# A change to a kernel

A Trainium2 kernel in raw Bass. Each change is traced through the code before it is run; then its result is given, and at the end why.

## The inputs

From the reference program:

~~~python
D_MODEL = 1024
BATCH = 1
SEQ = 512
DEPTH = 1
HEAD_DIM = 64
FOX_HEADS = 4
FOX_W = FOX_HEADS * HEAD_DIM
CONV_W = 256
CONV_K = 3
MLSTM_HEADS = 4
MLSTM_W = MLSTM_HEADS * HEAD_DIM
MLSTM_CHUNK = 64
SWA_Q_HEADS = 8
SWA_KV_HEADS = 2
SWA_W = SWA_Q_HEADS * HEAD_DIM
SWA_KV_W = SWA_KV_HEADS * HEAD_DIM
WINDOW = 128
Q_BLOCK = 128
REL_BUCKETS = 32
REL_MAX_DIST = 128
N_BRANCH = 4
D_FF = -(-8 * D_MODEL // (3 * 256)) * 256
EPS = 1e-6
SPLIT_SIZES = (FOX_W, FOX_W, FOX_W, FOX_HEADS,
               CONV_W, CONV_W, CONV_W,
               MLSTM_W, MLSTM_W, MLSTM_W, MLSTM_HEADS, MLSTM_HEADS, MLSTM_W,
               SWA_W, SWA_KV_W, SWA_KV_W,
               N_BRANCH * D_MODEL)
IN_COLS = sum(SPLIT_SIZES)
N_MIXERS = 3
N_LAYERS_NSA = len(range(0, DEPTH, N_MIXERS))
N_LAYERS_GDN = len(range(1, DEPTH, N_MIXERS))
N_LAYERS_DIFF = len(range(2, DEPTH, N_MIXERS))
NSA_HEADS = 16
NSA_GROUPS = 4
NSA_HPG = NSA_HEADS // NSA_GROUPS
CMP_BLOCK = 32
CMP_STRIDE = 16
def setup_inputs(seed=0):
    out = dict(first_inputs(seed))
    for name, value in second_inputs(seed + 1).items():
        if name != "x":
            out[name + "_2"] = value
    return out
def setup_inputs(seed=0):
    import zlib
    import numpy as np
    out = dict(_drawn_inputs(seed))
    spreads = {}
    factors = {'fox_q_gain': 6.518,
     'fox_k_gain': 6.408,
     'mlstm_i_bias': 64.0,
     'mlstm_h_gain': 3.758,
     'swa_q_gain': 8.0,
     'swa_k_gain': 8.0,
     'swa_sinks': 8.0,
     'mem_norm_w_2': 8.0,
     'final_norm_w_2': 8.124,
     'norm_mix_w_2': 8.0,
     'norm_cross_w_2': 8.0,
     'norm_ffn_w_2': 4.981,
     'nsa_pe_k_2': 8.0,
     'nsa_pe_v_2': 8.0}
    for name, (base, spread) in spreads.items():
        noise = np.random.default_rng([zlib.crc32(name.encode()), seed]).standard_normal(out[name].shape)
        drawn = base * np.exp(spread * noise) if base else spread * noise
        out[name] = __import__('jax').numpy.asarray(drawn.astype(out[name].dtype))
    for name, factor in factors.items():
        out[name] = (out[name] * factor).astype(out[name].dtype)
    return out
~~~

## The kernel

This version passes the check below. Parts that the changes do not touch are left out, as marked.

~~~python
from contextlib import ExitStack
import numpy as np
import concourse.bass as bass
from concourse import mybir
F32 = mybir.dt.float32
F32R = mybir.dt.float32r
ALU = mybir.AluOpType
ACT = mybir.ActivationFunctionType
AXX = mybir.AxisListType.X
P = 128
S = 512
D = 1024
NT = S // P
ND = D // P
BANK = 512
# ... lines 16 to 26 left out
FG = NF // 2
# ... lines 28 to 34 left out
MEM = 256
CA_H, CA_D = 4, 256
RING = 6
SPLIT = 4
HELD = 3
PLAIN = 2
# ... lines 41 to 104 left out
class Chain:
    def __init__(self, eng, sem):
        self.eng, self.sem, self.n = eng, sem, 0
    def __call__(self, ins):
        self.n += 1
        ins.then_inc(self.sem, 1)
        self.eng.wait_ge(self.sem, self.n)
def build(nc, w, out):
    ctx = ExitStack()
    with ctx:
# ... lines 115 to 153 left out
        u_high, u_low, u_low_v, u_used, u_sums, lifted, first_out, combined = (
            sem(k) for k in ("u_high", "u_low", "u_low_v", "u_used", "u_sums", "lifted", "first_out", "combined"))
        stored = sem("stored")
# ... lines 157 to 166 left out
        def weight_plan():
# ... lines 168 to 194 left out
            for half in range(2):
                cols('nsa_w_out_2', half * BANK, BANK)
            for d in range(ND):
                cols('ca_wkv_2', d * P)
            for half in range(2):
                cols('ca_wkv_2', D + half * BANK, BANK)
            for d in range(ND):
                cols('ca_wq_2', d * P)
            for half in range(2):
                cols('ca_wo_2', half * BANK, BANK)
            for f0 in range(0, NF, FG):
# ... lines 206 to 210 left out
                for half in range(2):
                    cols('ffn_w_down_2', half * BANK, BANK, f0, FG)
# ... lines 213 to 241 left out
        def wait_loaded(eng, n):
            eng.wait_ge(w_ready[n % RING], 16 * (n // RING + 1))
# ... lines 244 to 253 left out
        def split_high(a, end):
            while state["high"] < min(end, len(plan)):
                n = state["high"]
                wait_loaded(a, n)
                if n in freed:
                    a.wait_ge(u_used, freed[n])
# ... lines 260 to 263 left out
        def split_low(g, end):
            while state["low"] < min(end, len(plan)):
                n = state["low"]
                g.wait_ge(w_hi, plain_no[n] + 1)
                nc.gpsimd.tensor_tensor(tile_view(w_low, n, SPLIT), tile_view(ring, n, RING),
                                        tile_view(w_high, n, SPLIT), ALU.subtract).then_inc(w_lo, 1)
                state["low"] += 1
# ... lines 271 to 274 left out
        def product(ps, stationary, moving, first, last):
            (sh, sl), (mh, ml_) = stationary, moving
            nc.tensor.matmul(ps, lhsT=sh, rhs=mh, start=first, stop=False)
            nc.tensor.matmul(ps, lhsT=sh, rhs=ml_, start=False, stop=False)
            return nc.tensor.matmul(ps, lhsT=sl, rhs=mh, start=False, stop=last)
# ... lines 280 to 283 left out
        def scaled(vector, dst, src, by):
            if vector:
                return nc.vector.tensor_scalar(dst, src, by, None, ALU.mult)
            return nc.scalar.activation(dst, src, ACT.Copy, scale=by)
        x_in = [sem(f"x_in{t}") for t in range(NT)]
        class NormTiles:
            def __init__(self, name, sc, src, gain, dst, halves, banks=(0, 1, 2, 3), h=None, gain_buf=None):
# ... lines 291 to 294 left out
                (self.gain_in, self.squared, self.biased, self.rooted, self.scaled, self.turned, self.high, self.low,
                 self.chain) = (sem(f"{name}_{s}", sc) for s in
                                ("gain_in", "squared", "biased", "rooted", "scaled", "turned", "high", "low", "chain"))
# ... lines 298 to 308 left out
            def bias(self, v, tiles):
                v.wait_ge(self.squared, tiles)
                nc.vector.tensor_scalar(stat[:, 12:12 + tiles], stat[:, 0:tiles], 1.0 / D, EPS,
                                        ALU.mult, ALU.add).then_inc(self.biased, 1)
            def root(self, a, t):
# ... lines 314 to 317 left out
                nc.scalar.activation(stat[:, 8 + t:9 + t], stat[:, 4 + t:5 + t], ACT.Sqrt, bias=bias,
                                     scale=1.0 / D).then_inc(self.rooted, 1)
            def scale(self, v, t):
                if t == 0 and self.weight is not None:
                    v.wait_ge(self.gain_in, 16)
                elif t == 0:
                    v.wait_ge(self.gain_in, 1)
                v.wait_ge(self.rooted, t + 1)
                nc.vector.reciprocal(stat[:, 16 + t:17 + t], stat[:, 8 + t:9 + t]).then_inc(self.chain, 1)
                v.wait_ge(self.chain, t + 1)
                for c in range(2):
                    cut = slice(c * BANK, (c + 1) * BANK)
                    to = self.src[:, t, cut] if self.dst is None else self.h[:, t % 2, cut]
                    nc.vector.scalar_tensor_tensor(to, self.src[:, t, cut], stat[:, 16 + t:17 + t], self.gain[:, cut],
                                                   ALU.mult, ALU.mult).then_inc(self.scaled, 1)
            def turn(self, pe, t):
                for c in range(2):
                    pe.wait_ge(self.scaled, 2 * t + c + 1)
# ... lines 336 to 342 left out
            def _parts(self, t, c):
                cut, four = slice(t * P, (t + 1) * P), slice(4 * c, 4 * c + 4)
                return (self.banks[2 * (t % 2) + c].rearrange("p (d s) -> p d s", s=P),
                        self.dst[0][:, four, cut], self.dst[1][:, four, cut])
# ... lines 347 to 356 left out
        class MemoryNorm:
            def __init__(self, sc, mem, trash, gain):
                self.mem, self.trash, self.gain = mem, trash, gain
                (self.mem_in, self.squared, self.rooted, self.scaled, self.turned, self.high, self.low, self.chain) = (
                    sem(f"memn_{s}", sc) for s in
                    ("in", "squared", "rooted", "scaled", "turned", "high", "low", "chain"))
            def turn(self, pe, t):
                pe.wait_ge(self.scaled, t + 1)
# ... lines 365 to 370 left out
        def memory_norm(block, m, vacant):
# ... lines 372 to 377 left out
            def _(a):
# ... lines 379 to 383 left out
                nc.scalar.activation(stat[:, 122:124], stat[:, 120:122], ACT.Sqrt, bias=eps,
                                     scale=1.0 / D).then_inc(m.rooted, 1)
            @block.vector
            def _(v):
# ... lines 388 to 390 left out
                for t in range(2):
                    nc.vector.scalar_tensor_tensor(m.mem[:, t, :], m.mem[:, t, :], stat[:, 124 + t:125 + t], m.gain[:, :],
                                                   ALU.mult, ALU.mult).then_inc(m.scaled, 1)
        class MemorySplit:
            def __init__(self, m, high, low):
                self.m, self.high_to, self.low_to = m, high, low
            def parts(self, u):
                t, c = u // 2, u % 2
                cut, four = slice(t * P, (t + 1) * P), slice(4 * c, 4 * c + 4)
                return (bank[u].rearrange("p (d s) -> p d s", s=P), self.high_to[:, four, cut], self.low_to[:, four, cut])
# ... lines 401 to 412 left out
        def token_stage(block, name, actT, kt, chunks, evac, engines, tiles=NT, norm_gain=None, norm_dst=None,
# ... lines 414 to 421 left out
            with ExitStack() as sc:
                out_v, out_a, chain, tile_done = (sem(f"{name}_{k}", sc) for k in ("outv", "outa", "chain", "tile"))
                norm = NormTiles(f"{name}n", sc, x, norm_gain, norm_dst, True,
                                 banks[len(chunks) % 2], *norm_bufs) if norm_gain is not None else None
                store = norm is not None and norm_dst is None
                @block.tensor
                def _(pe):
                    for c, (n0, per, width, wname) in enumerate(slots):
# ... lines 430 to 436 left out
                        def products(s, kk, wh, wl, t):
                            k = s * (1024 // width) + kk
                            tok_ = slice(t * P, (t + 1) * P)
# ... lines 440 to 445 left out
                        held = min(HELD, per) if norm is not None and c == len(slots) - 1 else 0
# ... lines 447 to 458 left out
                        for t in range(tiles if held else 0):
# ... lines 460 to 467 left out
                            if t >= 1 and not store:
# ... lines 469 to 472 left out
                                norm.turn(pe, t - 1)
                        if held and not store and last_turn:
                            norm.turn(pe, tiles - 1)
                def empty(eng, vector):
                    link = Chain(eng, chain) if vector else None
                    for c, (n0, per, width, _) in enumerate(slots):
                        last = norm is not None and c == len(slots) - 1
                        if not vector:
                            split_high(eng, n0 + per + SPLIT - 1)
                        if not last:
                            eng.wait_ge(w_used, n0 + per)
                        for t in range(tiles):
                            if last and t < tiles - 1:
                                eng.wait_ge(tile_done, t + 1)
                            elif last:
                                eng.wait_ge(w_used, n0 + per)
                            if engines(c)[t] == vector:
                                evac(c, t, bank[banks[c % 2][t]][:, 0:width], link)\
                                    .then_inc(out_v if vector else out_a, 1)
                            if last:
                                norm.scale(eng, t)
                                if t >= 1 and not store:
                                    norm.low_part(eng, t - 1)
                        if ahead is not None and vector and c == 0:
                            ahead["sums"](eng)
                        if ahead is not None and vector and c == len(slots) - 1:
                            ahead["low_v"](eng)
                        if norm is not None and c == 0:
                            norm.bias(eng, tiles)
                            if between is not None:
                                between["v"](eng)
                    if norm is not None and not store:
                        norm.low_part(eng, tiles - 1)
                @block.vector
                def _(v):
                    empty(v, True)
                @block.scalar
                def _(a):
                    if sum(n_v) < tiles * len(chunks):
                        empty(a, False)
                    if norm is not None:
                        (n0, per, width, _) = slots[-1]
                        split_high(a, n0 + SPLIT)
                        for t in range(tiles):
                            a.wait_ge(out_v, t + 1)
                            norm.square(a, t, 0, BANK)
# ... lines 519 to 521 left out
                        for t in range(tiles):
                            a.wait_ge(out_v, tiles + t + 1)
                            norm.square(a, t, BANK, BANK)
                            norm.root(a, t)
                            if t >= 1 and not store:
                                norm.high_part(a, t - 1)
# ... lines 528 to 532 left out
                        if not store:
                            norm.high_part(a, tiles - 1)
# ... lines 535 to 540 left out
                def _(g):
                    if ahead is not None:
                        split_low(g, n)
                        ahead["low"](g)
                    else:
                        if norm is not None and not store and not filled:
                            split_low(g, n + 2)
                            g.wait_ge(norm.scaled, 2 * tiles)
                        split_low(g, n + SPLIT)
                @block.sync
                def _(sp):
                    if norm is not None:
                        load_weights(sp, slots[-1][0] - RING + 4)
                        sp.wait_ge(w_used, slots[0][0] + 1)
                        norm.load(sp)
                    load_weights(sp, n + SPLIT + filled)
                    if store:
                        ov = out.rearrange("o (t p) d -> p (o t) d", p=P)
                        for t in range(tiles):
                            sp.wait_ge(norm.scaled, 2 * t + 2)
                            sp.dma_start(ov[:, t, :], x[:, t, :]).then_inc(stored, 16)
                        sp.wait_ge(stored, 16 * tiles)
            state["used"] = n
            return out_v, out_a, norm
        def feature_stage(block, name, actT, ncols, tiles, parts, kt=ND, bank0=0, vacant=no_wait, between=no_wait):
            n0 = state["used"]
            with ExitStack() as sc:
                high, low = sem(f"{name}_high", sc), sem(f"{name}_low", sc)
                @block.tensor
                def _(pe):
                    for i, wname in enumerate(tiles):
                        between(pe, i)
                        vacant(pe, i)
                        wh, wl = tile_for(pe, n0 + i, wname)
                        for k in range(kt):
                            mm = product(bank[(bank0 + i) % 8][:, 0:ncols], (wh[:, k, :], wl[:, k, :]),
                                         (actT[0][:, k, 0:ncols], actT[1][:, k, 0:ncols]), k == 0, k == kt - 1)
# ... lines 578 to 592 left out
                def _(g):
                    split_low(g, n0 + len(tiles) + SPLIT)
# ... lines 595 to 602 left out
        def residual_add(c, t, ps, link):
            dst = x[:, t, c * BANK:(c + 1) * BANK]
            return nc.vector.tensor_tensor(dst, dst, ps, ALU.add)
# ... lines 606 to 666 left out
        def part(h):
            return slice(HD * (h % 2), HD * (h % 2) + HD)
        def q_tile(t):
            return slice(t * P, (t + 1) * P)
# ... lines 671 to 745 left out
        turned_qk, qk_v, qk_a, w_high_qk, feat_v, feat_a, convd, conv_high, conv_low = (
            sem(f"a_{k}", mixers) for k in
            ("turned_qk", "qk_v", "qk_a", "w_high_qk", "feat_v", "feat_a", "convd", "conv_high", "conv_low"))
# ... lines 749 to 770 left out
        def evac_chunk(eng, c, t, link):
# ... lines 772 to 779 left out
        def evac_feature(i, vector):
# ... lines 781 to 783 left out
            if i < 8:
                return scaled(True, mqkT[:, i - 6, :], ps, HD ** -0.5) if vector else \
                    nc.scalar.activation(mqkT[:, i - 6, :], ps, ACT.Copy, scale=HD ** -0.5)
# ... lines 787 to 791 left out
        def half(c):
            return [True, False, True, False]
        def by_vector(c):
            return [True] * NT if c in (2, 3) else half(c)
# ... lines 796 to 807 left out
        def _(pe):
            pe.wait_ge(row_in, 16)
            pe.wait_ge(ones_set, 1)
            for i in range(2):
                mm = nc.tensor.matmul(bank[4 + i][:, :], lhsT=ones_row[:, :], rhs=gain_row[:, i * BANK:(i + 1) * BANK],
# ... lines 813 to 968 left out
            def values(p):
                if p >= 1:
                    pe.wait_ge(divided, p)
                for b, unit in enumerate(pairs[p]["units"]):
# ... lines 973 to 975 left out
                    for j, (_, val) in enumerate(keys):
                        cut = slice(j * P, (j + 1) * P)
# ... lines 978 to 1036 left out
        def _(a):
# ... lines 1038 to 1049 left out
            for c in range(n_chunks):
# ... lines 1051 to 1067 left out
                if c == 3:
                    a.wait_ge(summed_qk, 1)
                    nc.scalar.activation(stat[:, 72:144], stat[:, 0:72], ACT.Sqrt, bias=eps, scale=1.0 / HD).then_inc(rooted, 1)
# ... lines 1071 to 1077 left out
            def qk_out(i):
                a.wait_ge(turned_qk, i + 1)
                scaled(False, qkT[:, i, :], bank[5 + i % 3], qk_gain(i)).then_inc(qk_a, 1)
            def window_high(i):
                a.wait_ge(turned_qk, i + 1)
                src, gain = bank[5 + i % 3], qk_gain(i)
                for g in range(2):
                    if i < 8:
                        nc.scalar.activation(wq[4 * g + i - 4][part(g), :], src[part(g), :], ACT.Copy,
                                             scale=gain[part(g), :]).then_inc(w_high_qk, 1)
                    else:
                        for e in range(2):
                            nc.scalar.activation(wk[g][part(e), :], src[part(g), :], ACT.Copy,
                                                 scale=gain[part(g), :]).then_inc(w_high_qk, 1)
# ... lines 1092 to 1112 left out
            for i in range(2):
                a.wait_ge(convd, i + 1)
# ... lines 1115 to 1119 left out
            def merge_part():
                def sum_high(d):
                    a.wait_ge(added, 2 * ND + d + 1)
                    nc.scalar.activation(mT[:, d, :], acc[:, d, :], ACT.Copy, scale=0.5).then_inc(mhigh, 1)
                for u in range(n_units):
# ... lines 1125 to 1136 left out
                    nc.scalar.activation(gate[:, u % 2, :], bank[G0 + u % 2], ACT.Tanh, scale=0.5).then_inc(sig, 1)
# ... lines 1138 to 1179 left out
            nc.scalar.activation(tokv[:, :, 256:512], tokv[:, :, 256:512], ACT.Tanh, scale=0.5).then_inc(sigm, 1)
            merge.upto(after_memory_units + 8)
            a.wait_ge(sums, 1)
            nc.scalar.activation(stat[:, 32:32 + nht], stat[:, 16:16 + nht], ACT.Sqrt, bias=eps,
                                 scale=1.0 / HD).then_inc(root, 1)
            merge.upto(all_slices)
        @block.vector
        def _(v):
# ... lines 1188 to 1204 left out
            for c in range(n_chunks):
# ... lines 1206 to 1211 left out
                if c == 2:
# ... lines 1213 to 1220 left out
                    nc.vector.tensor_reduce(stat[:, mid:end], sqr[:, mid:end, :], AXX, ALU.add).then_inc(summed_qk, 1)
# ... lines 1222 to 1234 left out
            def qk_out(i):
                v.wait_ge(turned_qk, i + 1)
                src, gain = bank[5 + i % 3], qk_gain(i)
                if i == 2:
                    scaled(True, qkT[part(0), i, :], src[part(0), :], gain[part(0), :])
                    scaled(True, fk_odd[0][part(1), :], src[part(1), :], gain[part(1), :]).then_inc(qk_v, 1)
                else:
                    scaled(True, qkT[:, i, :], src, gain).then_inc(qk_v, 1)
# ... lines 1243 to 1267 left out
            def convolve():
# ... lines 1269 to 1272 left out
                for i in range(2):
# ... lines 1274 to 1278 left out
                    nc.vector.tensor_tensor(convT[:, i, :], convT[:, i, :], cx[:, 4 + i, 2:514], ALU.mult).then_inc(convd, 1)
# ... lines 1280 to 1306 left out
            def merge_part():
# ... lines 1308 to 1311 left out
                for u in range(n_units):
# ... lines 1313 to 1320 left out
                    if b == 0:
                        nc.vector.scalar_tensor_tensor(acc[:, d, :], gate[:, u % 2, :], 1.0, bank[B0],
                                                       ALU.add, ALU.mult).then_inc(weighed, 1)
                    else:
                        nc.vector.scalar_tensor_tensor(gate[:, u % 2, :], gate[:, u % 2, :], 1.0, bank[B0],
                                                       ALU.add, ALU.mult).then_inc(weighed, 1)
                        v.wait_ge(weighed, u + 1)
                        nc.vector.tensor_tensor(acc[:, d, :], acc[:, d, :], gate[:, u % 2, :], ALU.add).then_inc(added, 1)
# ... lines 1329 to 1398 left out
            nc.vector.tensor_reduce(stat[:, 16:16 + nht], hq, AXX, ALU.add).then_inc(sums, 1)
# ... lines 1400 to 1415 left out
        def _(g):
# ... lines 1417 to 1432 left out
            for s in range(steps):
                merge.upto(slices_after_step(s - 1))
                p = s - 2
                if p >= 0:
                    g.wait_ge(divided, p + 1)
                    nc.gpsimd.tensor_tensor(pairs[p]["out"], put[:, :, 0:HD], put[:, :, HD:P],
                                            ALU.add).then_inc(collected, 1)
# ... lines 1440 to 1484 left out
        def residual_back(c, t, ps, link):
            if c == 0 and t == 0:
                link.eng.wait_ge(x_back, 16 * NT)
            return residual_add(c, t, ps, link)
        _, _, norm1 = token_stage(block, "wmerge", (mT, mL), ND, [('w_merge_out', BANK)] * 2, residual_back, all_v,
# ... lines 1490 to 1492 left out
        HALF = S // 2
# ... lines 1494 to 1502 left out
        class Seven:
            def __init__(self, sums, spare):
                self.sums, self.spare = sums, spare
            def source(self, r, name):
                n = seven_at[r]
                first, second = tile_view(ring, n, RING), tile_view(ring, n + 1, RING)
                if name == "S3" and self.spare(r) is not None:
                    return bank[self.spare(r)].rearrange("p (k c) -> p k c", c=P)
                return {"A11": first[:, 0:4, :], "A12": first[:, 4:8, :], "A21": second[:, 0:4, :], "A22": second[:, 4:8, :],
# ... lines 1512 to 1517 left out
            def add_first(self, v, r, lifts):
# ... lines 1519 to 1522 left out
                if lifts:
                    v.wait_ge(lifted, lifts)
# ... lines 1525 to 1527 left out
                nc.vector.tensor_tensor(src("S1"), src("A22"), a21, ALU.add).then_inc(u_sums, 1)
            def add_more(self, v, r, lifts):
                src = lambda name: self.source(r, name)
                if r:
                    v.wait_ge(u_low_v, r)
                nc.vector.tensor_tensor(src("S3"), src("A11"), src("S3") if lifts else src("A21"), ALU.subtract).then_inc(u_sums, 1)
                v.wait_ge(u_sums, 4 * r + SUMS["S3"])
                if r:
                    v.wait_ge(u_low, 6 * (r - 1) + LOWS["S2"])
                nc.vector.tensor_tensor(src("S2"), src("A22"), src("S3"), ALU.subtract).then_inc(u_sums, 1)
# ... lines 1538 to 1543 left out
            def high(self, a, r, name):
# ... lines 1545 to 1552 left out
                else:
                    a.wait_ge(u_used, 7 * r + j + 1 - 2 * SPLIT)
# ... lines 1555 to 1560 left out
            def low_by_vector(self, v, r):
                j = OPERANDS.index("S3")
                v.wait_ge(u_high, 7 * r + j + 1)
                nc.vector.tensor_tensor(operand_place(w_low, r, j), self.source(r, "S3"), operand_place(w_high, r, j),
                                        ALU.subtract).then_inc(u_low_v, 1)
# ... lines 1566 to 1572 left out
        def token_half(name):
            i, j = int(name[1]) - 1, int(name[2]) - 1
            return slice(4 * i, 4 * i + 4), slice(HALF * j, HALF * j + HALF)
        def ffn_stage(block, name, gate_w, up_w, actT, bufs, taps, f0, plain, r0, sets, act_bank, ready, vacant, spare_free,
                      halfway=None):
            n0 = state["used"]
            seven, g, sl, val, first, raw_, th, tl, t_raw, t_sum, t_high, t_low = bufs
            act = bank[act_bank]
            def seven_of(f):
                return r0 + f - plain
            def is_seven(f):
                return plain <= f < FG
            def lifts(r):
                ahead_ = FG - PLAIN
                return r + 1 - (r > ahead_) - (r > ahead_ + 2 * FG - PLAIN)
            with ExitStack() as sc:
                silued, acted, copied, tapped, convd_1, convd, high, low = (
                    sem(f"{name}_{k}", sc) for k in ("silued", "acted", "copied", "tapped", "convd_1", "convd", "high", "low"))
                def out_of(f):
                    return [bank[i][:, 0:HALF] for i in sets[f % 2]]
                @block.tensor
                def _(pe):
# ... lines 1595 to 1600 left out
                    if plain:
                        first_half, second_half = slice(0, HALF), slice(HALF, S)
                        pe.wait_ge(ready.norm.low, NT)
                        plain_part(0, 0, first_half)
                        ready.norm.turn(pe, NT - 1)
# ... lines 1606 to 1609 left out
                    for f in range(1, plain):
                        for i in range(2):
                            plain_part(f, i, slice(0, S)).then_inc(w_used, 1)
                    for f in range(plain, FG):
                        r = seven_of(f)
                        a_, b_, c_ = out_of(f)
                        if plain and f in (plain, plain + 1):
# ... lines 1617 to 1621 left out
                        def seventh(operand, other, to, last=False):
                            wh, wl = seven.operand(pe, r, operand)
# ... lines 1624 to 1626 left out
                            else:
                                mh, ml_ = th[:, int(other[1]) - 1], tl[:, int(other[1]) - 1]
                                if plain and f == plain:
                                    pe.wait_ge(t_low, (2, 1, 3, 4)[int(other[1]) - 1])
                            for k in range(4):
                                mm = product(to, (wh[:, k, :], wl[:, k, :]), (mh[:, k, :], ml_[:, k, :]), k == 0, k == 3)
                                if last and k == 0:
                                    mm.then_inc(w_used, 2)
                            mm.then_inc(u_used, 1)
                        seventh("A11", "B11", a_)
                        if plain and f == plain + 1:
                            pe.wait_ge(acted, f - 1)
                        seventh("S2", "T2", b_)
                        if plain and f == plain:
                            pe.wait_ge(acted, f - 1)
                        seventh("S1", "T1", c_)
                        pe.wait_ge(combined, 7 * r + STEPS["U2"])
                        seventh("S3", "T3", b_)
                        pe.wait_ge(first_out, r + 1)
                        seventh("A12", "B21", a_)
                        pe.wait_ge(combined, 7 * r + STEPS["U3"])
                        seventh("A22", "T4", b_)
                        pe.wait_ge(combined, 7 * r + STEPS["U4"])
                        seventh("S4", "B22", c_, True)
                @block.scalar
                def _(a):
                    def tap_last(f):
                        if is_seven(f):
                            a.wait_ge(combined, 7 * seven_of(f) + STEPS["C12"])
# ... lines 1656 to 1660 left out
                        nc.scalar.activation(act if is_seven(f) else sl[:, f % 2, :], g[:, f % 2, 2:], ACT.Copy,
                                             scale=taps(2, f0 + f)).then_inc(tapped, 1)
                    def silu(f):
                        if taps is not None:
                            c = act if is_seven(f) else sl[:, f % 2, :]
                            a.wait_ge(convd, f + 1)
                            nc.scalar.activation(c, c, ACT.Silu).then_inc(silued, 1)
                            return
                        src = sl[:, f % 2, :]
                        if is_seven(f):
                            a.wait_ge(combined, 7 * seven_of(f) + STEPS["C12"])
# ... lines 1672 to 1676 left out
                        nc.scalar.activation(act if is_seven(f) else sl[:, f % 2, :], src, ACT.Silu).then_inc(silued, 1)
# ... lines 1678 to 1680 left out
                    def keep_first(r):
                        a.wait_ge(u_used, 7 * r + 1)
                        if r:
                            a.wait_ge(combined, 7 * (r - 1) + STEPS["C11"])
                        nc.scalar.activation(first, out_of(f)[0], ACT.Copy).then_inc(first_out, 1)
                    for f in range(FG + 1):
                        r, more = seven_of(f), is_seven(f + 1)
                        early, begins = plain and f == plain - 1, f == plain
                        if begins:
                            keep_first(r)
                        if is_seven(f):
                            seven.high(a, r, "A22")
                        if f == 0:
                            spare_free(a)
                            if plain:
                                nc.scalar.activation(stat[:, 126:127], eps, ACT.Silu)
                        if f >= 1 and taps is None:
# ... lines 1698 to 1700 left out
                        if more:
                            seven.lift(a, r + 1)
                        if is_seven(f):
                            if not begins:
                                keep_first(r)
                        elif f < FG:
                            split_high(a, n0 + 2 * plain)
# ... lines 1708 to 1710 left out
                        if early:
                            for operand in ("A11", "S2", "S1"):
                                seven.high(a, r + 1, operand)
                        if f >= 1 and taps is None:
                            high_part(f - 1)
                        if is_seven(f):
                            seven.high(a, r, "S4")
                        if f >= 1 and taps is not None:
                            silu(f - 1)
                        for operand in ("A11", "S2") if more and not early else ():
                            seven.high(a, r + 1, operand)
                        if early:
                            seven.high(a, r + 1, "S3")
                            seven.high(a, r + 1, "A12")
                        if f >= 1 and taps is not None:
                            high_part(f - 1)
                        if more and not early:
                            for operand in ("S1", "S3", "A12"):
                                seven.high(a, r + 1, operand)
# ... lines 1730 to 1734 left out
                def _(v):
                    if taps is not None and plain:
                        nc.vector.memset(g[:, :, 0:2], 0.0).then_inc(t_raw, 1)
                    def conv(f):
                        v.wait_ge(tapped, f + 1)
                        c = act if is_seven(f) else sl[:, f % 2, :]
                        nc.vector.scalar_tensor_tensor(c, g[:, f % 2, 1:513], taps(1, f0 + f), c, ALU.mult, ALU.add).then_inc(convd_1, 1)
                        v.wait_ge(convd_1, f + 1)
                        nc.vector.scalar_tensor_tensor(c, g[:, f % 2, 0:512], taps(0, f0 + f), c, ALU.mult, ALU.add).then_inc(convd, 1)
                    def gated(f):
                        v.wait_ge(silued, f + 1)
                        if is_seven(f):
                            v.wait_ge(combined, 7 * seven_of(f) + STEPS["C21"])
# ... lines 1748 to 1756 left out
                    def token_sums():
                        v.wait_ge(ready.norm.low, 2 * NT)
                        b11, b22, b12, b21 = raw_
                        for to, q in ((b11, "B11"), (b12, "B12"), (b22, "B22"), (b21, "B21")):
                            d, tk = token_half(q)
                            nc.vector.tensor_tensor(to, hT[:, d, tk], hL[:, d, tk], ALU.add).then_inc(t_raw, 1)
                        v.wait_ge(t_raw, 4 + (taps is not None))
                        nc.vector.tensor_tensor(b11, b12, b11, ALU.subtract).then_inc(t_sum, 1)
                        nc.vector.tensor_tensor(b12, b22, b12, ALU.subtract).then_inc(t_sum, 1)
                        v.wait_ge(t_sum, 2)
                        nc.vector.tensor_tensor(b22, b22, b11, ALU.subtract).then_inc(t_sum, 1)
                        v.wait_ge(t_sum, 3)
                        nc.vector.tensor_tensor(b21, b21, b22, ALU.subtract).then_inc(t_sum, 1)
                    def token_lows(which):
                        for i in which:
                            v.wait_ge(t_high, (1, 3, 2, 4)[i])
                            nc.vector.tensor_tensor(tl[:, i], raw_[i], th[:, i], ALU.subtract).then_inc(t_low, 1)
# ... lines 1774 to 1785 stand in the diff
                        begins = f == plain
# ... lines 1787 to 1819 stand in the diff
                            if f >= 2:
                                v.wait_ge(acted, f - 1)
                            v.wait_ge(combined, 7 * r + STEPS["U2"])
                            nc.vector.tensor_tensor(c21, b_, c12, ALU.add).then_inc(combined, 1)
# ... lines 1824 to 1829 stand in the diff
                            v.wait_ge(u_used, 7 * r + 5)
                            nc.vector.tensor_tensor(c11, a_, first, ALU.add).then_inc(combined, 1)
                        if f >= 1 and taps is not None:
                            low_part(f - 1)
# ... lines 1834 to 1840 stand in the diff
                            v.wait_ge(combined, 7 * r + STEPS["U4"])
                            nc.vector.tensor_tensor(c12, c12, c_, ALU.add).then_inc(combined, 1)
                @block.gpsimd
                def _(g_):
                    for f in range(FG):
                        r = seven_of(f)
                        if halfway is not None and f == FG // 2:
                            halfway(g_, r)
                        if is_seven(f):
                            seven.low(g_, r, "A22")
                            seven.low(g_, r, "S4")
                        else:
                            split_low(g_, n0 + 2 * plain)
                        if is_seven(f + 1):
                            for operand in ("A11", "S2", "S1", "A12"):
                                seven.low(g_, r + 1, operand)
                    state["low"] = n0 + 2 * FG
                    split_low(g_, n0 + 2 * FG + SPLIT)
# ... lines 1859 to 1863 left out
        class Normed:
            def __init__(self, norm):
                self.norm = norm
            def __call__(self, pe, _):
                pe.wait_ge(self.norm.low, 2 * NT)
# ... lines 1869 to 1881 left out
        def ffn(block, name, gate_w, up_w, down_w, taps, norm_gain, norm_dst, normed_before, r0, clear_in, cleared):
            with ExitStack() as sc:
# ... lines 1884 to 1892 left out
                first = sb(f"{name}_first", [P, HALF], sc)
                t_raw, t_sum, t_high, t_low = (sem(f"{name}_t_{k}", sc) for k in ("raw", "sum", "high", "low"))
                g = sb(f"{name}_g", [P, 2, S + 2], sc) if taps is not None else None
                r1 = r0 + FG - PLAIN
                seven = Seven(sums, lambda r: 7 if r < r1 else 6 if r > r1 else None)
                bufs = (seven, g, sl, val, first[:, :], [quarters[:, i] for i in range(4)], th, tl, t_raw, t_sum, t_high, t_low)
                def passed_by_all(u):
                    passed = list(stage_sems)
                    def clear(g_, r):
                        if u == 0:
                            g_.wait_ge(t_low, 4)
                        g_.wait_ge(u_used, 7 * (r - 1))
                        g_.wait_ge(u_high, 7 * (r - 1))
                        g_.wait_ge(combined, 7 * (r - 1))
                        clear_passed(g_, passed, cleared)
                    return clear
                low, acted = ffn_stage(block, f"{name}u0", gate_w, up_w, actT, bufs, taps, 0, PLAIN, r0, ((0, 1, 5), (4, 2, 3)), 6,
# ... lines 1910 to 1923 left out
                def high_ahead(a):
                    for operand in ("A11", "S2", "S1", "S3", "A12"):
                        seven.high(a, r1, operand)
                def low_ahead(g_):
                    for operand in ("A11", "S2", "S1", "A12"):
                        seven.low(g_, r1, operand)
                def sums_ahead(v):
                    seven.add_first(v, r1, 0)
                    seven.add_more(v, r1, 0)
                    seven.add_last(v, r1)
                def low_v_ahead(v):
                    seven.low_by_vector(v, r1)
                out_v, _, _ = token_stage(block, f"{name}d0", actT, FG, [(down_w, BANK)] * 2, residual_add, all_v,
# ... lines 1937 to 1940 left out
                low, acted = ffn_stage(block, f"{name}u1", gate_w, up_w, actT, bufs, taps, FG, 0, r1, ((2, 3, 4), (7, 0, 1)), 5,
# ... lines 1942 to 1954 left out
                return token_stage(block, f"{name}d1", actT, FG, [(down_w, BANK)] * 2, residual_add, all_v,
# ... lines 1956 to 1990 left out
        va_at, vb_at, k_at, nsa_end = n0 + 20, n0 + 23, n0 + 25, n0 + 29
# ... lines 1992 to 2026 left out
        def _(pe):
# ... lines 2028 to 2033 left out
            def feature(n, b):
                feature_part(n, b, slice(0, S)).then_inc(w_used, 1)
# ... lines 2036 to 2099 left out
            first_half, second_half = slice(0, HALF), slice(HALF, S)
# ... lines 2101 to 2147 left out
        def _(a):
# ... lines 2149 to 2181 left out
            for i in range(8):
                split_high(a, q_at(i) + SPLIT)
                a.wait_ge(w_used, q_at(i) + 1)
                for src, h in query_parts(i):
                    nc.scalar.activation(nq[0:HD, h, :], src, ACT.Copy, scale=HD ** -0.5).then_inc(nq_high, 1)
# ... lines 2187 to 2195 left out
            split_high(a, k_at + SPLIT)
            keep_keys(0)
            split_high(a, k_at + 1 + SPLIT)
            block_copy(0)
            block_exp(1)
            keep_keys(1)
            split_high(a, k_at + 2 + SPLIT)
            block_copy(1)
            block_exp(2)
            block_exp(3)
            split_high(a, k_at + 3 + SPLIT)
            block_copy(2)
# ... lines 2208 to 2214 stand in the diff
                copy(False, *block_sum(1, i)).then_inc(c_done, 1)
            split_high(a, nsa_end + SPLIT)
        @block.vector
        def _(v):
            link = Chain(v, c_chain)
            def blocks_low(i):
                for u in range(4 * i, 4 * i + 4):
                    v.wait_ge(b_high, u + 1)
                    blk, pos = block_of(u)
                    nc.vector.scalar_tensor_tensor(blkl[:, u % 8, :], blk, pos, blkh[:, u % 8, :],
                                                   ALU.add, ALU.subtract).then_inc(b_low, 1)
            def hidden_out(kv):
# ... lines 2227 to 2235 left out
            def soften(t):
# ... lines 2237 to 2243 left out
                link(nc.vector.tensor_tensor(sv_, src[:, :, 0, :], mask, ALU.add))
                link(nc.vector.tensor_tensor(sv_, sv_, src[:, :, 1, :], ALU.add))
# ... lines 2246 to 2248 left out
            def norm_blocks(t):
                sv_ = cscores[:, t % 2, :, :]
                v.wait_ge(c_exped, t + 1)
                link(nc.vector.tensor_reduce(stat[:, 60:76], sv_, AXX, ALU.add))
# ... lines 2253 to 2302 left out
                key_low(i)
            v.wait_ge(c_summed, 2)
            for i in (1, 3):
                copy(True, *block_sum(1, i)).then_inc(c_done, 1)
        @block.gpsimd
        def _(g):
            g.wait_ge(norm_mix.low, 2 * NT)
            nc.gpsimd.memset(kcp[:, :, :, P:P + 1], 0.0).then_inc(zeroed, 1)
            g.wait_ge(zeroed, 1)
            nc.gpsimd.memset(vcmp[:, :, :], 0.0).then_inc(zeroed, 1)
            split_low(g, k_at + 3 + SPLIT)
            for i in range(0, 8, 2):
# ... lines 2315 to 2321 stand in the diff
            kw = w['nsa_ck_w2_2'].rearrange("(k p) c -> p k c", p=P)
            sp.dma_start(w2k[:, :, 0:HD], kw).then_inc(w2_in, 16)
            sp.dma_start(w2k[:, :, HD:P], kw).then_inc(w2_in, 16)
            sp.dma_start(w2v[:, :, :], w['nsa_cv_w2_2'].rearrange("(k p) c -> p k c", p=P)).then_inc(w2_in, 16)
            load_weights(sp, k_at + 3)
            for g in range(NSA_G):
                for part_ in (hT, hL):
                    if part_ is hT:
                        sp.wait_ge(k_high, 2 * g + 2)
                    else:
                        sp.wait_ge(k_low_g, g + 1)
                        sp.wait_ge(k_low, g + 1)
                    for kb in (g, 4 + g):
                        sp.dma_start(part_[HD:P, kb, :].bitcast(F32), part_[0:HD, kb, :].bitcast(F32)).then_inc(k_twice[g], 16)
            load_weights(sp, nsa_end + SPLIT)
        state["used"] = nsa_end
        npairs = [(g, t, hp, b) for g in range(NSA_G) for t in range(NT) for hp in range(2) for b in range(2)]
        n_np = len(npairs)
        (p_scored, p_peaked, p_exped, p_inverted, p_scaled, p_turned, p_high, p_low, p_summed, p_added, p_chain, o_high, o_low, o_low_v) = (
            sem(f"np_{k}", nsa) for k in
            ("scored", "peaked", "exped", "inverted", "scaled", "turned", "high", "low", "summed", "added", "chain", "o_high", "o_low", "o_low_v"))
# ... lines 2343 to 2353 left out
        def _(pe):
# ... lines 2355 to 2377 left out
            def values(p):
# ... lines 2379 to 2385 left out
                for j in range(t + 1):
                    cut = slice(j * P, (j + 1) * P)
                    first, last = b == 0 and j == 0, b == 1 and j == t
                    if not last:
                        mm = nc.tensor.matmul(to, lhsT=nv[:, j, kb, :], rhs=nprobT[:, at_:at_ + 2, cut], start=first, stop=False)
                    mm = nc.tensor.matmul(to[0:HD], lhsT=nv[:, j, kb, 0:HD], rhs=nprobL[:, at_:at_ + 2, cut],
                                          start=False, stop=False)
                    if last:
                        mm = nc.tensor.matmul(to, lhsT=nv[:, j, kb, :], rhs=nprobT[:, at_:at_ + 2, cut], start=False, stop=True)
# ... lines 2395 to 2437 left out
        def _(v):
            link = Chain(v, p_chain)
            for s in range(n_np + 6):
# ... lines 2441 to 2454 left out
                if s >= 6 and s % 2 == 0:
# ... lines 2456 to 2462 left out
                    link(nc.vector.tensor_tensor(dst, src[0:HD], dst, ALU.add))
                    nc.vector.tensor_tensor(dst, src[HD:P], dst, ALU.add).then_inc(p_added, 1)
# ... lines 2465 to 2521 left out
        nsa_out, _, norm2 = token_stage(block, "nsaO", (hT, hL), ND, [('nsa_w_out_2', BANK)] * 2, residual_add, all_v,
# ... lines 2523 to 2537 left out
        def value_parts(c, t, ps, link):
            cut = slice(c * BANK, (c + 1) * BANK)
            return split_values(link, cv_[0][:, t, cut], cv_[1][:, t, cut], ps)
        cv_out, _, _ = token_stage(block, "cv", (memT, memL), ND, [('ca_wkv_2', BANK)] * 2, value_parts, all_v,
                                   tiles=2, banks=((4, 5), (6, 7)), vacant=after_ck)
        (q_high, q_low, x_scored, x_peaked, x_exped, x_scaled, x_turned, x_high, x_low, x_summed, o_high_, o_low_, x_chain) = (
            sem(f"x_{k}", cross) for k in
            ("q_high", "q_low", "scored", "peaked", "exped", "scaled", "turned", "high", "low", "summed", "o_high", "o_low", "chain"))
# ... lines 2546 to 2605 left out
        def _(a):
# ... lines 2607 to 2627 left out
            for i in range(ND):
# ... lines 2629 to 2635 left out
                nc.scalar.activation(cq[0][:, i, :], bank[i % 4], ACT.Copy, scale=CA_D ** -0.5).then_inc(q_high, 1)
# ... lines 2637 to 2643 left out
        def _(v):
# ... lines 2645 to 2654 left out
            def norm_pair(p):
                v.wait_ge(x_exped, 2 * p + 2)
                link(nc.vector.reciprocal(x_recip[p % 2], x_total[p % 2]))
                for r in range(2):
                    cut = slice(r * MEM, (r + 1) * MEM)
# ... lines 2660 to 2743 left out
~~~

## The check

Each version is built for the chip and then run in the instruction-level simulator with its race detector on. The run must end, and the outputs must be finite and agree with the reference within bounds. A version can fail by a data race, a semaphore race, a deadlock, NaN or inf, wrong values, a read of memory that it has not written, or a refusal by the build. The simulator fills memory that was never written with NaN and refuses most reads of bytes that still belong to an earlier tile.

## Change 1, to the kernel above

~~~diff
--- before.py
+++ after.py
@@ -1774,12 +1774,20 @@
                     def quarters_of(f):
                         gate_ = sl[:, f % 2, :] if taps is None else g[:, f % 2, 2:]
                         return gate_[:, 0:HALF], gate_[:, HALF:S], val[:, f % 2, 0:HALF], val[:, f % 2, HALF:S]
+                    def combine_first(f):
+                        r, c12 = seven_of(f), quarters_of(f)[1]
+                        v.wait_ge(u_used, 7 * r + 2)
+                        v.wait_ge(first_out, r + 1)
+                        if f >= 2:
+                            v.wait_ge(silued if taps is None else convd, f - 1)
+                        nc.vector.tensor_tensor(c12, out_of(f)[1], first, ALU.add).then_inc(combined, 1)
                     for f in range(FG + 1):
                         r, more = seven_of(f), is_seven(f + 1)
                         early = plain and f == plain - 1
+                        ahead_, after_ = early and taps is not None, bool(plain) and f == plain and taps is not None
                         if plain and f == 0:
                             token_sums()
-                            token_lows((1, 0))
+                            token_lows((1, 0) if taps is None else (1, 0, 2, 3))
                         if early:
                             seven.add_first(v, r + 1, lifts(r + 1))
                             seven.add_more(v, r + 1, lifts(r + 1))
@@ -1787,33 +1795,27 @@
                         if is_seven(f):
                             c11, c12, c21, c22 = quarters_of(f)
                             a_, b_, c_ = out_of(f)
-                        def combine_first():
-                            v.wait_ge(u_used, 7 * r + 2)
-                            v.wait_ge(first_out, r + 1)
-                            if f >= 2:
-                                v.wait_ge(silued if taps is None else convd, f - 1)
-                            nc.vector.tensor_tensor(c12, b_, first, ALU.add).then_inc(combined, 1)
-                        if begins:
-                            combine_first()
+                        if begins and taps is None:
+                            combine_first(f)
                         if f >= 1 and taps is None:
                             gated(f - 1)
                         elif f >= 1:
                             conv(f - 1)
-                        if early:
+                        if early and taps is None:
                             token_lows((2,))
                         if more and not early and taps is None:
                             seven.add_first(v, r + 1, lifts(r + 1))
                         if is_seven(f) and not begins:
-                            combine_first()
+                            combine_first(f)
                         if more and not early and taps is not None:
                             seven.add_first(v, r + 1, lifts(r + 1))
-                        if more and not early:
+                        if more and not early and not after_:
                             seven.add_more(v, r + 1, lifts(r + 1))
                         if f >= 1 and taps is None:
                             low_part(f - 1)
                         elif f >= 1:
                             gated(f - 1)
-                        if early:
+                        if early and taps is None:
                             token_lows((3,))
                         if is_seven(f):
                             v.wait_ge(u_used, 7 * r + 4)
@@ -1824,6 +1826,11 @@
                             v.wait_ge(combined, 7 * r + STEPS["U3"])
                             nc.vector.tensor_tensor(c22, c21, c_, ALU.add).then_inc(combined, 1)
                             nc.vector.tensor_tensor(c12, c12, c_, ALU.add).then_inc(combined, 1)
+                        if more and after_:
+                            seven.add_more(v, r + 1, lifts(r + 1))
+                        if ahead_:
+                            combine_first(f + 1)
+                            seven.low_by_vector(v, r + 1)
                         if more:
                             seven.add_last(v, r + 1)
                         if is_seven(f):
@@ -1834,7 +1841,7 @@
                         if is_seven(f):
                             v.wait_ge(u_used, 7 * r + 6)
                             nc.vector.tensor_tensor(c21, c21, b_, ALU.add).then_inc(combined, 1)
-                        if more:
+                        if more and not ahead_:
                             seven.low_by_vector(v, r + 1)
                         if is_seven(f):
                             v.wait_ge(u_used, 7 * r + 7)
@@ -2208,7 +2215,7 @@
             a.wait_ge(w_used, nsa_end)
             for i in range(8):
                 key_high(i)
-                if i == 1:
+                if i == 0:
                     block_copy(3)
             a.wait_ge(c_summed, 2)
             for i in (0, 2):
@@ -2315,7 +2322,6 @@
                 src, kb = key_parts[i]
                 g.wait_ge(k_high, i + 1)
                 nc.gpsimd.tensor_tensor(hL[0:HD, kb, :], src, hT[0:HD, kb, :], ALU.subtract).then_inc(k_low_g, 1)
-            split_low(g, nsa_end + SPLIT)
         @block.sync
         def _(sp):
             load_weights(sp, n0 + 1)
~~~

### Trace

1. Hunks in order.
 - `combine_first` becomes a function of f. It reads PSUM bank `out_of(f)[1]` and `first`, writes c12, and increments `combined`.
 - New flags `ahead_` and `after_`. Both require a nonzero `plain` and `taps is not None`.
 - With taps, `token_lows` runs all four at f == 0, in order (1,0,2,3).
 - The old closure and `if begins: combine_first()` go. The call is now under `begins and taps is None` or `is_seven(f) and not begins`.
 - `add_more` is held back when `after_`.
 - New block after the U4 sum: late `add_more`; with `ahead_`, `combine_first(f + 1)` and `low_by_vector(r + 1)`. The trailing `low_by_vector` is skipped for `ahead_`.
 - ScalarE, NSA stage: `block_copy(3)` follows `key_high(0)` instead of `key_high(1)`.
 - GpSimd, NSA stage: the last `split_low(g, nsa_end + SPLIT)` is removed.

2. Sizes. D_FF = 11*256 = 2816, so 22 tiles of 128 features, and FG = NF // 2 = 11. PLAIN = 2. Each `ffn` calls `ffn_stage` twice: u0 with plain 2 (banks (0,1,5) and (4,2,3)), u1 with plain 0 (banks (2,3,4) and (7,0,1)). The same `taps` goes to both.

3. u0 with taps, f = 0. `token_lows` waits `t_high` for 3, 1, 2, 4. Could the fourth come too late? The ScalarE lines that raise `t_high` are left out. The sums they need (`t_sum` 1 to 4) are all issued by `token_sums` before. `t_low` keeps the order 1,0,2,3, so PE's thresholds `(2, 1, 3, 4)` still name the right entries.

4. u0, f = 1: `add_first(r0)`, `add_more(r0)`, `conv(0)`, `gated(0)`, then `combine_first(2)`. It waits `u_used >= 7*r0+2`, `first_out >= r0+1`, `convd >= 1`.
 - PE reaches S2*T2 with A11 and S2 split, and T2 needs `t_low >= 1`. Neither needs `add_last(r0)`, the S3 low part or `low_part(0)`, the items now behind the wait.
 - ScalarE reaches `keep_first(r0)` at its f = 2 after `silu(0)` (needs convd 1, given), the S3 and A12 high parts (sums given), and `high_part(0)`, whose source `gated(0)` has passed. S4's high part comes later on that queue.
 - c12 is g slot 0, last read by `conv(0)`; `convd >= 1` closes that overwrite. VectorE reads bank 1 while PE goes on to bank 5.
 No cycle shows in the printed lines.

5. `low_by_vector(r0)` then waits `u_high` 7*r0+4, which ScalarE has raised by its f = 1. PE needs that low part only for S3*T3, after `combined` U2, which is already issued. `add_last(r0)` follows; S4 is wanted only by PE's seventh product.

6. u0, f = 2 with `after_`: `conv(1)`, `add_first(r0+1)`, `gated(1)`, the U sums, then `add_more(r0+1)`. ScalarE's `high(r0+1, "S2")` waits for that sum. Does VectorE need something behind it? `gated(1)` needs `silu(1)`, which ScalarE issues before the A11/S2 high parts. The wait `u_used >= 7*r0+4` needs only S3*T3. `low_part(1)` comes after `add_more`. The chain resolves. From f = 3 on, `not begins` calls `combine_first(f)` as before.

7. u1 with taps, plain = 0, f = 0. Run the flags:
 - `begins = f == plain` gives 0 == 0, True.
 - `is_seven(0)` is `0 <= 0 < 11`, True.
 - `early = plain and ...` is 0, so `ahead_` is 0; `after_` is False.
 Calls to `combine_first` for f = 0: `if begins and taps is None` is False; `if is_seven(f) and not begins` is False; `if ahead_` is False. There is no earlier trip in which `f + 1` is 0. Before the change, `if begins: combine_first()` ran here for either kind of taps. So for r = r1 neither c12 = b_ + first nor its `combined` increment is issued.

8. Does anyone depend on it? `combined` stands at 7*r1 after the earlier tiles, seven each. It must reach 7*r1 + STEPS["U2"]; the step of this first sum is printed as the one VectorE awaits before `c21 = b_ + c12`. PE issues A11*B11, S2*T2, S1*T1 (`u_used` reaches 7*r1+3), then `pe.wait_ge(combined, 7 * r + STEPS["U2"])` before S3*T3. VectorE at f = 0 runs `add_first` and `add_more`, then `v.wait_ge(u_used, 7 * r + 4)`. Only S3*T3 can bring that count. PE waits on VectorE and VectorE on PE. ScalarE and GpSimd issue no increment of `combined` in the printed lines; ScalarE only waits on it.

9. Is `taps` ever set? The calls of `ffn` are left out, but `ffn` allocates `g` only `if taps is not None`, and every change in this region is made for that case. One feed-forward with convolution taps is the plain reading. If both calls passed None, the FFN hunks would do nothing.

10. GpSimd removal. The previous call reaches k_at+3+SPLIT = k_at+7; nsa_end = k_at+4, so the removed one covered the single tile k_at+7 = nsa_end+3. It belongs to the first half of `nsa_w_out_2`. `state["low"]` stays one lower, so the next `split_low`, at the latest in `nsaO`, issues it with its `w_hi` wait. Its ring slot is next needed by tile nsa_end+9. PE's own NSA tiles all have their low parts.

11. `block_copy(3)` one key earlier: its waits and PE's order there are left out. `a.wait_ge(w_used, nsa_end)` already precedes both positions, so all four key products are complete. Whether block 3's transposes need `key_high(1)` cannot be read.

12. Weighing: the missing sum in step 7 does not depend on the schedule. No stale value gets consumed first, because VectorE stops before reading c12 of that tile. The forecast is a hang in the second half of the feed-forward that has taps, with PE held at `combined` U2 and VectorE at `u_used` 7*r1+4.

Verdict before the run: it deadlocks (chance of passing: 4 in 100).

### Result

The version deadlocked.

~~~text
DeadlockException: Deadlock detected!
simulate(): machine quiescent with 18 timeline(s) still parked — deadlock:
  core 0 I-19887: parked on SemWait { wait: SyncWait { sync_type: semaphore, id: 110, ant_name: Some("u_low"), wait_mode: sem_ge_imm, wait_value: Some(186), wait_reg: None }, receive_overhead_ns: 0 }
  core 0 I-19933: parked on SemWait { wait: SyncWait { sync_type: semaphore, id: 116, ant_name: Some("combined"), wait_mode: sem_ge_imm, wait_value: Some(204), wait_reg: None }, receive_overhead_ns: 12 }
  core 0 I-20977: parked on SemWait { wait: SyncWait { sync_type: semaphore, id: 112, ant_name: Some("u_used"), wait_mode: sem_ge_imm, wait_value: Some(207), wait_reg: None }, receive_overhead_ns: 8 }
  core 0 I-21332: parked on SemWait { wait: SyncWait { sync_type: semaphore, id: 112, ant_name: Some("u_used"), wait_mode: sem_ge_imm, wait_value: Some(207), wait_reg: None }, receive_overhead_ns: 11 }
  core 0 I-21774: parked on SemWait { wait: SyncWait { sync_type: semaphore, id: 109, ant_name: Some("u_high"), wait_mode: sem_ge_imm, wait_value: Some(215), wait_reg: None }, receive_overhead_ns: 35 }
[cut]
~~~

## Trying a fix

Steps 7 and 8 found this. With r = 29, 7*r is 203: `combined` 204 is PE's wait at STEPS["U2"], and `u_used` 207 fits VectorE's `7 * r + 4` wait. The second 207 line, `u_low` 186 and `u_high` 215 likely queue behind them; the message is cut.

~~~diff
--- before.py
+++ after.py
@@ -1796,5 +1796,5 @@
                             c11, c12, c21, c22 = quarters_of(f)
                             a_, b_, c_ = out_of(f)
-                        if begins and taps is None:
+                        if begins and (taps is None or not plain):
                             combine_first(f)
                         if f >= 1 and taps is None:
~~~

For `plain` 0 with taps, `combine_first(0)` again runs first, as before the change, so `combined` reaches 204. With `plain` 2 and taps the early call at f = 1 remains the only one, so the count stays seven per tile. The run had already passed that half and the earlier hunks. The rest of the second half has its old order; the remaining risk is a race reported only later. Chance of passing: 93 in 100.

The patched version passed the check.

The run confirms the forecast, on the simulator and not on a chip. The patch cures the fault: it issues the missing first sum once and adds no other order. With `plain` 2 and `taps`, the early `combine_first(f + 1)`, the late `add_more` and the early `low_by_vector` all stay, so nothing of the change is given up. That the other three waits queue behind the pair was a guess from left-out lines. No run tested `block_copy(3)` or the removed `split_low` alone.

## Why change 1 failed

The rule that decides the case comes from the code: every wait needs its increment, on each way the stage is built. The Trainium skill's page on debugging hangs lists unsatisfiable semaphore waits as a usual cause, so a chip would hang too (not run). Before the change the plain `if begins:` protected these lines, since it issued `combine_first()` with and without `taps`, whatever `plain` was.

The trace in hindsight. The forecast was right, and by the true cause. Step 7 decided it by running the three flags for `plain` = 0, and step 8 named the pair of waits that the message shows. The result settles step 9's doubt: if the first `ffn` starts at tile 0, nine Seven tiles in each first half and eleven in each second half give r1 = 9 and then 29, so the call with `taps` is the second `ffn`. Steps 3, 9 and 11 leaned on left-out lines. The earlier `block_copy(3)` and the removed `split_low` of steps 10 and 11 are unchanged in the patched version, which passed this check with both in place.

To carry over. When a call under one condition is split into several guarded calls, evaluate every guard for each way the stage is built, here `plain` = 2 and `plain` = 0 with and without `taps`, and count that each tile which issued the call before still issues it exactly once.
